# A change to a kernel

A Trainium2 kernel in Tile. Each change is traced through the code before it is run; then its result is given, and at the end why.

## The inputs

From the reference program:

~~~python
D_MODEL = 1024
BATCH = 1
SEQ = 512
DEPTH = 1
PLE_DIM = 256
MLA_HEADS = 8
MLA_NOPE_DIM = 64
MLA_ROPE_DIM = 32
MLA_V_DIM = 64
Q_LORA_RANK = 384
KV_LORA_RANK = 256
SB_HEADS = 8
SB_HEAD_DIM = 64
MLA_WIDTH = MLA_HEADS * MLA_V_DIM
SB_WIDTH = SB_HEADS * SB_HEAD_DIM
MIX_WIDTH = MLA_WIDTH + SB_WIDTH
IN_SPLITS = (Q_LORA_RANK,
             Q_LORA_RANK + KV_LORA_RANK,
             Q_LORA_RANK + KV_LORA_RANK + MLA_ROPE_DIM,
             Q_LORA_RANK + KV_LORA_RANK + MLA_ROPE_DIM + SB_WIDTH,
             Q_LORA_RANK + KV_LORA_RANK + MLA_ROPE_DIM + 2 * SB_WIDTH)
IN_COLS = Q_LORA_RANK + KV_LORA_RANK + MLA_ROPE_DIM + 3 * SB_WIDTH
ROPE_THETA = 10000.0
Q_BLOCK = 128
N_EXPERTS = 32
TOP_K = 4
D_FF = 1024
SWIGLU_LIMIT = 7.0
SWIGLU_ALPHA = 1.702
EXPERT_BLOCK = 128
RMS_EPS = 1e-6
MAX_POS_OFFSET = 4096
kernel_name = "hybrid_mla_stickbreak_moe_ple"
_drawn_inputs = setup_inputs
def setup_inputs(seed: int = 0) -> dict:
    key = jax.random.key(seed)
    ks = jax.random.split(key, 24)
    def nrm(k, shape, scale):
        return jax.random.normal(k, shape, jnp.float32) * scale
    def gain(k, shape):
        return 1.0 + 0.05 * jax.random.normal(k, shape, jnp.float32)
    offsets = jax.random.randint(ks[2], (BATCH, 1), 0, MAX_POS_OFFSET, dtype=jnp.int32)
    positions = offsets + jnp.arange(SEQ, dtype=jnp.int32)[None, :]
    return {
        'x': nrm(ks[0], (BATCH, SEQ, D_MODEL), 1.0),
        'p': nrm(ks[1], (DEPTH, BATCH, SEQ, PLE_DIM), 1.0),
        'positions': positions,
        'w_in': nrm(ks[3], (DEPTH, D_MODEL, IN_COLS), D_MODEL ** -0.5),
        'g_attn': gain(ks[4], (DEPTH, D_MODEL)),
        'g_cq': gain(ks[5], (DEPTH, Q_LORA_RANK)),
        'w_uq': nrm(ks[6], (DEPTH, Q_LORA_RANK, MLA_HEADS * (MLA_NOPE_DIM + MLA_ROPE_DIM)), Q_LORA_RANK ** -0.5),
        'g_ckv': gain(ks[7], (DEPTH, KV_LORA_RANK)),
        'w_ukv': nrm(ks[8], (DEPTH, KV_LORA_RANK, MLA_HEADS * (MLA_NOPE_DIM + MLA_V_DIM)), KV_LORA_RANK ** -0.5),
        'g_out_mla': gain(ks[9], (DEPTH, MLA_WIDTH)),
        'g_out_sb': gain(ks[10], (DEPTH, SB_WIDTH)),
        'w_o': nrm(ks[11], (DEPTH, MIX_WIDTH, D_MODEL), MIX_WIDTH ** -0.5),
        'g_moe': gain(ks[12], (DEPTH, D_MODEL)),
        'w_router': nrm(ks[13], (DEPTH, D_MODEL, N_EXPERTS), D_MODEL ** -0.5),
        'b_router': nrm(ks[14], (DEPTH, N_EXPERTS), 0.01),
        'w_gu': nrm(ks[15], (DEPTH, N_EXPERTS, D_MODEL, 2 * D_FF), D_MODEL ** -0.5),
        'b_gu': nrm(ks[16], (DEPTH, N_EXPERTS, 2 * D_FF), 0.01),
        'w_dn': nrm(ks[17], (DEPTH, N_EXPERTS, D_FF, D_MODEL), D_FF ** -0.5),
        'b_dn': nrm(ks[18], (DEPTH, N_EXPERTS, D_MODEL), 0.01),
        'g_ple': gain(ks[19], (DEPTH, D_MODEL)),
        'w_ple_gate': nrm(ks[20], (DEPTH, D_MODEL, D_MODEL), D_MODEL ** -0.5),
        'w_ple_proj': nrm(ks[21], (DEPTH, PLE_DIM, D_MODEL), PLE_DIM ** -0.5),
        'g_final': gain(ks[22], (D_MODEL,)),
    }
def setup_inputs(seed=0):
    import zlib
    import numpy as np
    out = dict(_drawn_inputs(seed))
    spreads = {}
    factors = {'b_router': 2.859, 'b_gu': 8.0, 'b_dn': 8.0, 'g_ple': 8.0}
    for name, (base, spread) in spreads.items():
        noise = np.random.default_rng([zlib.crc32(name.encode()), seed]).standard_normal(out[name].shape)
        drawn = base * np.exp(spread * noise) if base else spread * noise
        out[name] = __import__('jax').numpy.asarray(drawn.astype(out[name].dtype))
    for name, factor in factors.items():
        out[name] = (out[name] * factor).astype(out[name].dtype)
    return out
~~~

## The kernel

This version passes the check below. Parts that the changes do not touch are left out, as marked.

~~~python
import math
from contextlib import ExitStack
import concourse.bass as bass
import concourse.tile as tile
from concourse import mybir
from concourse.bass import ds
from concourse._compat import with_exitstack
F32 = mybir.dt.float32
F16 = mybir.dt.float16
BF16 = mybir.dt.bfloat16
I32 = mybir.dt.int32
U32 = mybir.dt.uint32
AF = mybir.ActivationFunctionType
OP = mybir.AluOpType
AX = mybir.AxisListType
PSUM = bass.MemoryType.PSUM
P = 128
D = 1024
SEQ = 512
NT = SEQ // P
KD = D // P
NE = 32
TOPK = 4
EPS = 1e-6
SW = 256.0
SX = 16.0
S = SW * SX
# ... lines 28 to 34 left out
RUNS = [(20, 21), (22, 23)]
# ... lines 36 to 39 left out
LAST = len(RUNS) - 1
@with_exitstack
def hybrid_layer(ctx: ExitStack, tc: tile.TileContext, x, p, positions, w_in, g_attn, g_cq, w_uq, g_ckv,
                 w_ukv, g_out_mla, g_out_sb, w_o, g_moe, w_router, b_router, w_gu, b_gu, w_dn, b_dn,
                 g_ple, w_ple_gate, w_ple_proj, g_final, out):
    nc = tc.nc
    V, A, G, PE, SY = nc.vector, nc.scalar, nc.gpsimd, nc.tensor, nc.sync
# ... lines 47 to 53 left out
    ring = ctx.enter_context(tc.tile_pool(name="ring", bufs=1))
    small = ctx.enter_context(tc.tile_pool(name="small", bufs=2))
    s8p = ctx.enter_context(tc.tile_pool(name="s8p", bufs=2, reuse_waits="tile"))
# ... lines 57 to 66 left out
    HL = ring.tile([P, 6, 4096], F16, name="hl")
    turn = {"raw": 0, "hl": 0}
    def raw16(s_, dt=F32):
        t = RAW[:, 2 * s_:2 * s_ + 2].rearrange("p a b -> p (a b)")
        return t if dt is F32 else t.bitcast(dt)
    def hl16(s_=None):
        if s_ is None:
            s_ = turn["hl"] % 2
            turn["hl"] += 1
        return HL[:, 2 * s_:2 * s_ + 2]
    def load(ap, kk, n):
        v = raw16(turn["raw"] % 2)[:, :kk * n].rearrange("p (k n) -> p k n", k=kk)
        turn["raw"] += 1
        if ap is not None:
            SY.dma_start(v, ap)
        return v
    def split_pieces(v, n):
        t = hl16()
        hv, lv = (t[:, q].rearrange("p (k n) -> p k n", k=v.shape[1]) for q in range(2))
        w = v.shape[2] // n
        for m in range(n):
            q = slice(m * w, (m + 1) * w)
            A.activation(hv[:, :, q], v[:, :, q], AF.Copy, scale=SW)
            V.scalar_tensor_tensor(lv[:, :, q], v[:, :, q], SW, hv[:, :, q], op0=OP.mult, op1=OP.subtract)
        return hv, lv
    def split_steps(v, scales, key):
        kk, n = v.shape[1], v.shape[2]
# ... lines 94 to 96 left out
        for k in range(kk):
            A.activation(hv[:, k], v[:, k], AF.Copy, scale=scales[:, k:k + 1])
            V.scalar_tensor_tensor(lv[:, k], v[:, k], scales[:, k:k + 1], hv[:, k], op0=OP.mult, op1=OP.subtract)
            yield 0.6 * n
    def split(v, scales=None):
        kk, n = v.shape[1], v.shape[2]
        t = hl16()
        hv, lv = (t[:, q, :kk * n].rearrange("p (k n) -> p k n", k=kk) for q in range(2))
        if scales is None:
            for k in range(0, kk, -(-kk // 2)):
                q = slice(k, min(kk, k + -(-kk // 2)))
                A.activation(hv[:, q], v[:, q], AF.Copy, scale=SW)
                V.scalar_tensor_tensor(lv[:, q], v[:, q], SW, hv[:, q], op0=OP.mult, op1=OP.subtract)
        else:
            for k in range(kk):
                A.activation(hv[:, k], v[:, k], AF.Copy, scale=scales[:, k:k + 1])
# ... lines 113 to 115 left out
    def kview(ap):
        return ap.rearrange("(k p) f -> p k f", p=P)
    acc = cst.tile([P, NT, D], F32, name="acc")
    xv = x.rearrange("(i p) d -> p i d", p=P)
    for i in range(NT):
        SY.dma_start(acc[:, i], xv[:, i])
    wiv = kview(w_in)
    r_qs = load(None, KD, 512)
    for m in range(4):
        SY.dma_start(r_qs[:, :, m * P:(m + 1) * P], wiv[:, :, 672 + m * P:672 + (m + 1) * P])
# ... lines 126 to 128 left out
    rows, jp, posr = t_[:48, :P], t_[:, P:2 * P], t_[:NT, 2 * P:3 * P]
    r0 = 0
    gcol = {}
    for name, g in (("attn", g_attn), ("cq", g_cq), ("ckv", g_ckv), ("om", g_out_mla), ("os", g_out_sb),
                    ("moe", g_moe), ("ple", g_ple)):
        n = g.shape[1] // P
        A.dma_start(rows[r0:r0 + n], g[0].rearrange("(k p) -> k p", p=P))
# ... lines 136 to 139 left out
    V.tensor_scalar(identf, jp, 0.0, None, op0=OP.is_equal)
# ... lines 141 to 145 left out
    V.tensor_scalar(cmask, jp, 0.0, NEG, op0=OP.is_gt, op1=OP.mult)
    smask = ap_.tile([P, P], BF16, name="smask")
    V.tensor_scalar(smask, jp, 0.0, NEG, op0=OP.is_le, op1=OP.mult)
# ... lines 149 to 154 left out
    before = cst.tile([P, P], F16, name="before")
    V.tensor_scalar(before, jp, 0.0, None, op0=OP.is_gt)
    slots = cst.tile([P, P], F16, name="slots")
    G.iota(slots, pattern=[[1, P]], base=-SHIFT, channel_multiplier=0, allow_small_or_imprecise_dtypes=True)
# ... lines 159 to 169 left out
    def rstd_of(ss, n, mul=1.0, name="rs"):
        w = ss.shape[1]
# ... lines 172 to 177 left out
    def hl(hi, lo, src, scale):
        A.activation(hi, src, AF.Copy, scale=scale)
        V.scalar_tensor_tensor(lo, src, scale, hi, op0=OP.mult, op1=OP.subtract)
    def mm3(ps, ah, al, bh, bl, first, last):
        PE.matmul(ps, ah, bh, start=first, stop=False, skip_group_check=True)
        PE.matmul(ps, ah, bl, start=False, stop=False, skip_group_check=True)
        PE.matmul(ps, al, bh, start=False, stop=last, skip_group_check=True)
# ... lines 185 to 189 left out
    PE.transpose(gps[:, :r0], rows[:r0], identf[:r0, :r0])
# ... lines 191 to 221 left out
    junk = cst.tile([P, D], BF16, name="junk")
    epsc = cst.tile([P, 1], F32, name="epsc")
    V.memset(epsc, EPS)
    xs2 = [s8p.tile([P, 2, D], F32, name="xs", tag="s8") for _ in range(2)]
    xs = [xs2[i // 2][:, i % 2] for i in range(NT)]
    for i in range(NT):
        ss = small.tile([P, 1], F32, name="ss", bufs=4)
        A.activation(junk, acc[:, i], AF.Square, accum_out=ss)
        sq_ = A.activation(ss, ss, AF.Sqrt, scale=1.0 / D, bias=epsc)
# ... lines 231 to 239 left out
        ps = mmp("xtp")
# ... lines 241 to 243 left out
    sqh = s8p.tile([P, 8, SEQ], F16, name="sqh", tag="s8")
    sql = s8p.tile([P, 8, SEQ], F16, name="sql", tag="s8")
    def sb_unit(w, off, m, scale):
        ps = mmp()
# ... lines 248 to 250 left out
        hl(sqh[:, off + m], sql[:, off + m], ps, scale / S)
    def tok_proj(ps, ah, al, w, c0, c1):
        kk = w[0].shape[1]
        for k in range(kk):
            mm3(ps, ah[:, k], al[:, k], w[0][:, k, c0:c1], w[1][:, k, c0:c1], k == 0, k == kk - 1)
    def tok_steps(ps, ah, al, w, c0, c1):
        kk = w[0].shape[1]
        for k in range(kk):
            mm3(ps, ah[:, k], al[:, k], w[0][:, k, c0:c1], w[1][:, k, c0:c1], k == 0, k == kk - 1)
            yield 1.26 * (c1 - c0)
    def tk(t, i):
        return t[:, :, i * P:(i + 1) * P]
    t_ = raw16(3, F16).rearrange("p (a b) -> p a b", b=512)
    vsh, vsl, cqh, cql = t_[:, :4], t_[:, 4:8], t_[:, 8:11], t_[:, 11:14]
    def vs_unit(i, w):
        ps = mmp()
        tok_proj(ps, tk(uTh, i), tk(uTl, i), w, 0, 512)
        hl(vsh[:, i], vsl[:, i], ps, SX / S)
# ... lines 269 to 273 left out
    def c_unit(i, w, n, nr, th, tl):
        ps = mmp()
        yield from tok_steps(ps[:, :n + nr], tk(uTh, i), tk(uTl, i), w, 0, n + nr)
# ... lines 277 to 279 left out
        A.activation(cs[:, :n], ps[:, :n], AF.Copy, scale=1.0 / S)
        A.activation(junk[:, :n], ps[:, :n], AF.Square, scale=1.0 / S, accum_out=ss)
        r = rstd_of(ss, n)
        V.tensor_scalar(cs[:, :n], cs[:, :n], r, None, op0=OP.mult)
        if nr:
            V.tensor_scalar(kr[:, i], ps[:, n:n + nr], 1.0 / S, None, op0=OP.mult)
            rope(kr[:, i:i + 1], i, 1)
        def rest():
# ... lines 288 to 290 left out
            hl(tk(th, i), tk(tl, i), tp[:, :n].rearrange("p (k t) -> p k t", t=P), SX)
        later[i, n] = rest
# ... lines 293 to 298 left out
        V.tensor_tensor(t1, x2, sb, op=OP.mult)
        V.tensor_tensor(t2, x1, sb, op=OP.mult)
        V.tensor_tensor(x1, x1, cb, op=OP.mult)
        V.tensor_tensor(x2, x2, cb, op=OP.mult)
        V.tensor_tensor(x1, x1, t1, op=OP.subtract)
        V.tensor_tensor(x2, x2, t2, op=OP.add)
    wrt = ap_.tile([P, KD, NE], F32, name="wrt")
    SY.dma_start(wrt, kview(w_router[0]))
    brt = ap_.tile([P, NE], F32, name="brt")
    SY.dma_start(brt, b_router.to_broadcast([P, NE]))
# ... lines 309 to 312 left out
    btab = rm.tile([64, 2 * D], F16, name="btab")
# ... lines 314 to 325 left out
        V.tensor_reduce(ecol, t96, axis=AX.X, op=OP.add)
        V.memset(permbd, 0.0)
        V.tensor_tensor(st256, identf[:64, 0:2], identf[:64, 32:34], op=OP.add)
        V.tensor_scalar(st256, st256, SW, None, op0=OP.mult)
        V.tensor_tensor(wrt, wrt, gc("moe").rearrange("p (k o) -> p k o", o=1).to_broadcast([P, KD, NE]), op=OP.mult)
        V.tensor_scalar(brt, brt, SX, None, op0=OP.mult)
    def bias_l():
        later["bgr"] = load(None, 1, 2 * D)[:, 0]
        for q in range(2):
            SY.dma_start(later["bgr"][q * 32:(q + 1) * 32], b_gu)
    def bias_w():
        b = later["bgr"]
        for c in range(0, 2 * D, 512):
            t = ap_.tile([P, 512], F16, name="bth", tag="t16h", bufs=T16)[32:64]
            A.activation(btab[0:32, c:c + 512], b[0:32, c:c + 512], AF.Copy, scale=SX)
            A.activation(t, b[32:64, c:c + 512], AF.Copy, scale=SX)
            V.scalar_tensor_tensor(btab[32:64, c:c + 512], b[32:64, c:c + 512], SX, t, op0=OP.mult, op1=OP.subtract)
            yield 300
# ... lines 344 to 354 left out
    def kv_unit(i):
        t = ap_.tile([P, 8, 96], F32, name="kt", tag="qkt", bufs=2)
        V.tensor_copy(t[:, :, 64:], kr[:, i:i + 1].to_broadcast([P, 8, 32]))
        for hg in range(2):
            ps = mmp()
            yield from tok_steps(ps, tk(ckh, i), tk(ckl, i), wq["kv"], hg * 512, (hg + 1) * 512)
            v = ps.rearrange("p (h c) -> p h c", h=4)
            A.activation(t[:, hg * 4:(hg + 1) * 4, :64], v[:, :, :64], AF.Copy, scale=1.0 / S)
            vh = vmh[:, i, hg * 256:(hg + 1) * 256].rearrange("p (h c) -> p h c", h=4)
            vl = vml[:, i, hg * 256:(hg + 1) * 256].rearrange("p (h c) -> p h c", h=4)
            hl(vh, vl, v[:, :, 64:], SX / S)
        later["k", i] = lambda: head_transposes(t, tk(kT[0][:96], i), tk(kT[1][:96], i))
    qT = [hl16(2)[:, q].rearrange("p (h t) -> p h t", h=8) for q in range(2)]
    def q_unit(i):
        t = ap_.tile([P, 8, 96], F32, name="qt", tag="qkt", bufs=2)
        for hg in range(2):
            ps = mmp()
            yield from tok_steps(ps[:, :384], tk(cqh, i), tk(cql, i), wq["q"], hg * 384, (hg + 1) * 384)
            A.activation(t[:, hg * 4:(hg + 1) * 4], ps[:, :384].rearrange("p (h c) -> p h c", h=4), AF.Copy,
                         scale=1.0 / S)
        rope(t[:, :, 64:], i, 8)
        later["q", i] = lambda: head_transposes(t, tk(qT[0][:96], i), tk(qT[1][:96], i))
# ... lines 377 to 379 left out
    def sb_stages(i, hs, o):
# ... lines 381 to 398 left out
        def soft():
# ... lines 400 to 402 left out
            A.activation(t, t, AF.Exp, scale=-1.0)
# ... lines 404 to 409 left out
        def sums():
            for n in range(len(hs)):
                for j in range(i + 1):
                    for jj in range(j, i + 1):
                        for s_ in st["s"]:
                            PE.matmul(blk(st["z"], n, j), ntri if jj == j else nones, blk(s_, n, jj), start=False,
                                      stop=jj == i, skip_group_check=True)
        def probs():
# ... lines 418 to 420 left out
            A.activation(ah[:, :w], t, AF.Copy, scale=1024.0)
# ... lines 422 to 429 left out
        return scores, soft, sums, probs, pv
    mla_scale = 96 ** -0.5
    def mla_stages(i, hs, o, rsum):
# ... lines 433 to 435 left out
        def scores():
            qh, ql = (tk(t_, i) for t_ in qT)
# ... lines 438 to 443 left out
        def soft():
# ... lines 445 to 450 left out
            for m, h in enumerate(hs):
                A.activation(pt[:, m * n:(m + 1) * n], ps[:, m * n:(m + 1) * n], AF.Exp, scale=sc,
# ... lines 453 to 457 left out
        def parts():
# ... lines 459 to 467 left out
        return scores, soft, transposes, parts, pv
    def units(i):
        g = {3: 1, 2: 1, 1: 2, 0: 4}[i]
        if g > 1:
            return [list(range(a + b, a + b + 2 * g, 2)) for b in range(0, 8, 2 * g) for a in range(2)]
# ... lines 473 to 475 left out
    def fill(ns):
        while dense and ns > 0:
            d = dense[0]
            if callable(d):
                dense.pop(0)
# ... lines 481 to 485 left out
            except StopIteration:
                dense.pop(0)
# ... lines 488 to 496 left out
    def group_out(i, g):
        ps = acco.pop((i, g))
        o = ap_.tile([P, 512], F32, name="o", tag="qkt", bufs=2)
        if g == 0:
            rsum = rs_t.pop(i)
# ... lines 502 to 506 left out
        else:
            A.activation(o, ps.rearrange("p h d -> p (h d)"), AF.Copy, scale=1.0 / (1024.0 * SX))
# ... lines 509 to 511 left out
        V.tensor_scalar(o, o, r, None, op0=OP.mult)
# ... lines 513 to 522 left out
    def wo_unit(i, n):
        ps = mmp()
        yield from tok_steps(ps, *mT[i], wq["o", n], 0, 512)
        V.scalar_tensor_tensor(acc[:, i, n * 512:(n + 1) * 512], ps, 1.0 / S, acc[:, i, n * 512:(n + 1) * 512],
                               op0=OP.mult, op1=OP.add)
    def route_half(i, q, st, last=False):
# ... lines 529 to 536 left out
        if q:
# ... lines 538 to 540 left out
            G.tensor_scalar(r, r, 1.0 / D, EPS, op0=OP.mult, op1=OP.add)
            G.tensor_tensor(r, r, mhalf[:, :1], op=OP.pow)
        else:
            A.activation(st[q], tp, AF.Copy)
# ... lines 545 to 547 left out
    def route(i):
        st = {}
        route_half(i, 0, st)
        yield 450
        route_half(i, 1, st)
        yield 450
        ps = mmp("lps")
# ... lines 555 to 557 left out
        yield 900
        top()
        yield 50
    def beside(main, side):
        for n, m in enumerate(c for g in main for c in g):
            yield m
            if n % 4 == 3 and side is not None:
# ... lines 565 to 567 left out
                else:
                    yield c
        if side is not None:
            yield from side
    def route_top(i, ps):
# ... lines 573 to 587 left out
        def rest():
# ... lines 589 to 593 left out
            A.activation(ex, lg, AF.Exp, scale=1.0 / SX, bias=nmx)
            V.tensor_tensor(ex, ex, M16[:, i], op=OP.mult)
            gs = small.tile([P, 1], F32, name="gs")
            V.tensor_reduce(gs, ex, axis=AX.X, op=OP.add)
            V.reciprocal(gs, gs)
            V.tensor_scalar(gs, gs, SX, None, op0=OP.mult)
            hl(X3[:, i, 0], X3[:, i, 1], ex, gs)
        return rest
    def u_parts(i, q):
        c = slice(q * 512, (q + 1) * 512)
        un = tmp32()
        V.scalar_tensor_tensor(un, acc[:, i, c], rmoe[:, i:i + 1], gmb[:, c], op0=OP.mult, op1=OP.mult)
        hl(uhl[0][:, i, c], uhl[1][:, i, c], un, SX)
    def run_ticks(ticks):
        n = len(ticks)
        for k in range(n + 2):
            now, ns, pre = ticks[k] if k < n else ([], FLUSH, None)
            prev = ticks[k - 1][0] if 0 < k <= n else []
            old = ticks[k - 2][0] if k >= 2 else []
            if pre is not None:
                pre()
            fill(ns / 2)
            for u, _ in now:
                u[0]()
            for u, _ in now:
                u[1]()
            fill(ns / 2)
            for u, _ in prev:
                u[2]()
            for u, _ in prev:
                u[3]()
            for u, end in old:
                u[4]()
                if end is not None:
                    end()
    later = {}
    def piece_cols(whole):
        return [c + 256 * h for c in ((0, 512, D, D + 512) if whole else (0, D, 512, D + 512)) for h in range(2)]
    def chunk_views(reg, whole=False):
        if isinstance(reg, int):
            gu, dn = w_gu[reg], w_dn[reg]
        else:
            gu = w_gu[ds(reg, 1)].rearrange("o d f -> (o d) f")
            dn = w_dn[ds(reg, 1)].rearrange("o d f -> (o d) f")
        gv, dv = kview(gu), kview(dn)
        r = []
        for c0 in piece_cols(whole):
            r.append(gv[:, :, c0:c0 + 256])
        for q in range(4):
            r.append(dv[:, 2 * q:2 * q + 2])
        return r
    wpv = kview(w_ple_gate[0])
    views = {"t": [kview(w_ple_proj[0]), p.rearrange("(i p) d -> p i d", p=P)]
             + [wpv[:, :, n * 256:(n + 1) * 256] for n in range(4)]}
    jobs = []
    for n_, us in enumerate(RUNS):
        jobs += {LAST - 1: [("t", 0), ("t", 1)], LAST: [("t", q) for q in range(2, 6)]}.get(n_, [])
        jobs += [(s_, q) for s_ in us for q in range(8)] + [(s_, q) for q in range(8, 12) for s_ in us]
    rawfree, hlfree, raws, parts, kept = [], [], {}, {}, []
    nld, nsp = 0, 0
    order = rm.tile([1, NE], I32, name="order")
    def native(j):
        return j[0] != "t" and j[1] >= 12 - NATIVE[CAPS[j[0]]]
    def raw_slot(s_, ap):
        v = RAW[:, s_, :ap.shape[1] * ap.shape[2]].rearrange("p (a b) -> p a b", a=ap.shape[1])
        SY.dma_start(v, ap)
        return v
    def issue():
        nonlocal nld
        while rawfree and len(kept) < later.get("keep", 0):
            kept.append(rawfree.pop(0))
        while nld < len(jobs) and rawfree and (jobs[nld][0] in (0, 1) or "order" in later):
            s_, q = jobs[nld]
            if s_ not in views:
                views[s_] = chunk_views(s_ if s_ < 2 else SY.value_load(order[0:1, s_:s_ + 1], min_val=0,
                                                                       max_val=NE - 1), CAPS[s_] <= 64)
            f = rawfree.pop(0)
            raws[s_, q] = f, raw_slot(f, views[s_][q])
            nld += 1
    def split_p(v, t):
        pT = [t[:, q * D:(q + 1) * D].rearrange("p (k t) -> p k t", k=2) for q in range(2)]
        for k in range(2):
            ps = later["pg"]("ptp")
            for i in range(NT):
                PE.transpose(ps[:, i * P:(i + 1) * P], v[:, i, k * P:(k + 1) * P], identf)
            hl(pT[0][:, k], pT[1][:, k], ps, SX)
        return pT
# ... lines 681 to 687 stand in the diff
                    return
                f, v = raws.pop(j)
                h = hlfree.pop(0)
                t = HL[:, h]
                if j == ("t", 1):
                    parts[j] = h, split_p(v, t)
                else:
                    w = [t[:, q * 2048:(q + 1) * 2048].rearrange("p (a b) -> p a b", a=v.shape[1]) for q in range(2)]
                    hl(w[0], w[1], v, SW)
                    parts[j] = h, w
                rawfree.append(f)
            nsp += 1
            issue()
    def take(j):
        advance(jobs.index(j) + AHEAD)
        assert j in parts or native(j) and j in raws, j
        return parts[j] if j in parts else (None, raws[j][1])
    def done(j):
        if j in parts:
            hlfree.append(parts.pop(j)[0])
        else:
            rawfree.append(raws.pop(j)[0])
        issue()
    FLUSH = 2600
    w_qs = split_pieces(r_qs, 4)
    r_ks = load(wiv[:, :, 1184:1696], KD, 512)
    for m in range(4):
        sb_unit(w_qs, 0, m, 0.5)
    w_ks = split(r_ks)
    r_vs = load(wiv[:, :, 1696:2208], KD, 512)
    for m in range(4):
        sb_unit(w_ks, 4, m, 0.25)
    w_vs = split(r_vs)
    r_cq = load(wiv[:, :, 0:384], KD, 384)
    for i in range(NT):
        vs_unit(i, w_vs)
    w_cq = split(r_cq)
    r_ckv = load(wiv[:, :, 384:672], KD, 288)
    def ckv_w():
        later["w"] = split(r_ckv)
        later["r_uq"] = load(kview(w_uq), 3, 768)
    def ukv_w():
        wq["kv"] = split(later["r_ukv"], gc("ckv", gw))
    def uq_w():
        wq["q"] = split(later["r_uq"], gc("cq", gw))
    def ukv_l():
        later["r_ukv"] = load(kview(w_ukv), 2, 1024)
    def ckv_unit(i):
        yield from c_unit(i, later["w"], 256, 32, ckh, ckl)
    def call(*key):
        dense.append(lambda: later.pop(key)())
    for i in range(NT):
        dense.append(c_unit(i, w_cq, 384, 0, cqh, cql))
        if i == 1:
            dense.append(ckv_w)
# ... lines 743 to 762 left out
    def zipped(a, b, ns, end, pre=None):
        n = max(len(a), len(b))
        r = []
        for k in range(n):
            us = a[k * len(a) // n:(k + 1) * len(a) // n] + b[k * len(b) // n:(k + 1) * len(b) // n]
            us = [(u, None) for u in us]
            if k == n - 1:
                us[-1] = (us[-1][0], end)
            r.append((us, ns, None if k else pre))
        return r
    def wo_load(n):
        later["r_wo", n] = load(kview(w_o)[:, :, n * 512:(n + 1) * 512], KD, 512)
    def wo_split(n):
        yield from split_steps(later["r_wo", n], gw[:, gcol["om"][0]:gcol["om"][0] + 8], ("o", n))
    def first_end():
        rest1[3] = group_out(3, 1)
    def first_pre():
# ... lines 780 to 782 left out
        SY.dma_start(gmb[:, :D], g_moe[0:1].to_broadcast([P, D]))
# ... lines 784 to 794 left out
    def tile_end(i):
        rest0 = group_out(i, 0)
        fill(1e9)
        rest1.pop(i)()
        if i:
            rest1[i - 1] = group_out(i - 1, 1)
        if i == 3:
            dense.append(wo_split(1))
            dense.append(lambda: rawfree.extend(range(4)) or issue())
        if i == 1:
            dense.append(lambda: rawfree.extend((6, 7)) or issue())
            uhl.extend(s8p.tile([P, NT, D], F16, name=n_, tag="s8") for n_ in ("uh", "ul"))
        if i:
            dense.append(rest0)
            dense.append(beside([wo_unit(i, 0), wo_unit(i, 1)], routes.pop()))
            routes.append(route(i))
            if i == 1:
                dense.extend(lambda q=q: u_parts(3, q) for q in range(2))
        else:
            later["rest0"] = rest0
# ... lines 815 to 821 left out
    later.pop("rest0")()
    rawfree.extend((4, 5))
    hlfree.extend((4, 5))
    advance(1)
    st = {}
    dense.append(beside([wo_unit(0, 0)], routes.pop()))
    dense.extend(lambda q=q: u_parts(2, q) for q in range(2))
    dense.append(lambda: route_half(0, 0, st, True))
    dense.append(wo_unit(0, 1))
    dense.extend(lambda q=q: u_parts(1, q) for q in range(2))
    fill(1e9)
    route_half(0, 1, st, True)
    ps = pz.tile([P, 512], F32, name="lps", tag="s")
# ... lines 835 to 841 left out
    moe = ExitStack()
    mp = mk = moe.enter_context(tc.tile_pool(name="moe", bufs=1, reuse_waits="tile"))
    ph_ = moe.enter_context(tc.tile_pool(name="ph", bufs=4, space=PSUM, reuse_waits="tile"))
    py_ = moe.enter_context(tc.tile_pool(name="py", bufs=2, space=PSUM, reuse_waits="tile"))
    pg_ = moe.enter_context(tc.tile_pool(name="pg", bufs=2, space=PSUM, reuse_waits="tile"))
    uh, ul = uhl
    hlfree.extend(range(4))
    def pg(name="pg"):
        return pg_.tile([P, 512], F32, name=name, tag="pg")
    later["pg"] = pg
# ... lines 852 to 858 left out
    def sort_keys():
        M3 = mk.tile([P, NT, 3, NE], F16, name="M3")
        V.tensor_copy(M3, M16.rearrange("p i (o e) -> p i o e", o=1).to_broadcast([P, NT, 3, NE]))
        cps = pg()
# ... lines 863 to 875 left out
        V.tensor_scalar(gtm, krow, kcol, None, op0=OP.is_gt)
        V.tensor_reduce(rank, gtm, axis=AX.X, op=OP.add)
        V.tensor_scalar(perm1, slotf[:96, :NE], rank, None, op0=OP.is_equal)
        later["rank"] = rank
    def sort_order():
        sps = pg()
# ... lines 882 to 884 left out
        later["order"] = True
        V.tensor_copy(srt.rearrange("p a s -> p (a s)"), sps[:, :2 * NE])
    def sort_perms():
        rank = later["rank"]
# ... lines 889 to 892 left out
    def sort_cols():
        xps = pg_.tile([P, 1024], F16, name="xps", tag="pg")
# ... lines 895 to 897 left out
    def sort_perm():
        xs_ps = pg()
# ... lines 900 to 908 left out
    def over_blocks():
        caps = mk.tile([P, NE], F32, name="caps")
        s0 = 0
        while s0 < NE:
            s1 = s0
            while s1 < NE and CAPS[s1] == CAPS[s0]:
# ... lines 915 to 921 left out
        V.tensor_scalar(nb, over, 0.0, None, op0=OP.is_gt)
# ... lines 923 to 928 left out
        V.tensor_tensor_scan(cb, nb, zr, 0.0, op0=OP.add, op1=OP.add)
        V.tensor_copy(tot, cb[0:1, NE - 1:NE])
        bpos = mk.tile([P, 1], F32, name="bpos")
        V.tensor_scalar(tb, cb, pcol, None, op0=OP.is_le)
        V.tensor_reduce(bpos, tb, axis=AX.X, op=OP.add)
# ... lines 934 to 936 left out
        V.tensor_tensor(fs, cb, nb, op=OP.subtract)
# ... lines 938 to 941 left out
        V.tensor_tensor(tb, boh, fs, op=OP.mult)
        V.tensor_reduce(binfo[:, 2:3], tb, axis=AX.X, op=OP.add)
        V.scalar_tensor_tensor(binfo[:, 2:3], pcol, 128.0, binfo[:, 2:3], op0=OP.mult, op1=OP.add)
    def over_rows():
        bps = pg()
# ... lines 947 to 951 left out
    bdr = [mp.tile([P, 512], F32, name="bdr", tag="yh", bufs=4)[:64] for _ in range(2)]
# ... lines 953 to 955 left out
    bdh, bdl = (mp.tile([P, D], F16, name="bd", tag="yl", bufs=4)[:64] for _ in range(2))
# ... lines 957 to 959 left out
    def bias_down(tiles):
        for i in tiles:
            for n in range(2):
                ps = pg()
                for q, b_ in enumerate((bdh, bdl)):
                    PE.matmul(ps, XT[:64, i], b_[:, n * 512:(n + 1) * 512], start=q == 0, stop=q == 1)
                V.scalar_tensor_tensor(acc[:, i, n * 512:(n + 1) * 512], ps, 1.0 / S,
# ... lines 967 to 974 left out
    def gather(oh, gate, c, n=1, parts=True, mid=None):
        if parts:
# ... lines 977 to 979 left out
        for h in range(2 if parts else 1):
            us = (uhl[h],) if parts else uhl
            for q in range(2):
                ps = pg()
                for k in range(4):
                    for j, u_ in enumerate(us):
                        for i in range(NT):
                            PE.matmul(ps[:, k * c:(k + 1) * c], u_[:, i, (q * 4 + k) * P:(q * 4 + k + 1) * P],
                                      oh[:, i, :c], start=i == 0 and j == 0, stop=i == NT - 1 and j == len(us) - 1)
                A.activation((xT[:, h] if parts else xT)[:, q * 4:(q + 1) * 4, :c],
                             ps[:, :4 * c].rearrange("p (k c) -> p k c", k=4), AF.Copy, scale=1.0 if parts else SW)
            if mid is not None and not h:
                mid()
        ps = pg()
        for i in range(NT):
            PE.matmul(ps[:c, 0:2 * n], oh[:, i, :c], gate(i), start=i == 0, stop=i == NT - 1)
        gcl = mp.tile([P, 1], F32, name="gcl", bufs=2)
# ... lines 997 to 999 left out
        for a in range(n):
            r = slice(a * w, (a + 1) * w)
            V.tensor_tensor(gcl[r], t4[r, a:a + 1], t4[r, n + a:n + a + 1], op=OP.add)
        tp = pg_.tile([P, 1024], F16, name="ohT_ps", tag="pg")
        for i in range(NT):
            PE.transpose(tp[:c, i * P:(i + 1) * P], oh[:, i, :c], ident)
        ohT = mp.tile([P, SEQ], F16, name="ohT", bufs=5)
        A.activation(ohT[:c], tp[:c, :SEQ], AF.Copy)
        return xT, gcl, ohT
    def up(get, put, xT, x0, brow, qs, c):
        cols = piece_cols(len(qs) > 4)
        hs, n = [], len(qs) * c
        for a in range(2):
            ps = ph_.tile([P, 512], F32, name="hps", tag="ph")
            for m in range(len(qs)):
                q = qs[a * len(qs) // 2 + m // 2]
                if m % 2 == 0:
                    slot, w = get(q)
# ... lines 1018 to 1021 left out
                for k in range(KD):
                    if slot is None:
# ... lines 1024 to 1036 left out
        V.tensor_scalar(glu[:, :n], hs[0], 1.0 / S, 7.0, op0=OP.mult, op1=OP.min)
        A.activation(glu[:, :n], glu[:, :n], AF.Gelu_apprx_sigmoid)
        V.tensor_scalar(ln[:, :n], hs[1], 7.0 * S, -7.0 * S, op0=OP.min, op1=OP.max)
        V.scalar_tensor_tensor(ln[:, :n], ln[:, :n], S, glu[:, :n], op0=OP.add, op1=OP.mult)
        return ln[:, :n].rearrange("p (m c) -> p m c", c=c)
    def down(y, get, put, acts, c):
        split_acts = {}
        for q in range(4):
            slot, w = get(8 + q)
            j = q // 2
            if slot is not None and j not in split_acts:
                t = mp.tile([P, 2, 4, P], F16, name="acts", bufs=2)
                split_acts[j] = [t[:, b, :, :c] for b in range(2)]
                hl(*split_acts[j], acts[j], SX / S)
            for m in range(q % 2 * 2, q % 2 * 2 + 2):
                for n in range(2):
                    first, end = q == 0 and m == 0, q == 3 and m == 3
                    cols = slice(n * 512, (n + 1) * 512)
                    if slot is None:
# ... lines 1056 to 1061 left out
    def down2(y, get, put, acts):
        for q in range(4):
            ws = [get(e, 8 + q)[1] for e in range(2)]
            for m in range(2):
                for n in range(2):
                    for e in range(2):
                        PE.matmul(y[n][e * 64:(e + 1) * 64], acts[e][:, 2 * q + m], ws[e][:, m, n * 512:(n + 1) * 512],
                                  start=q + m == 0, stop=q + m == 4, skip_group_check=True)
            for e in range(2):
                put(e, 8 + q)
    def y_out(y, gcl, c):
        yh = mp.tile([P, D], F16, name="yh", tag="yh", bufs=4)
        yl = mp.tile([P, D], F16, name="yl", tag="yl", bufs=4)
        for n in range(2):
            s_ = slice(n * 512, (n + 1) * 512)
            A.activation(yh[:c, s_], y[n][:c], AF.Copy, scale=gcl[:c])
            V.scalar_tensor_tensor(yl[:c, s_], y[n][:c], gcl[:c], yh[:c, s_], op0=OP.mult, op1=OP.subtract)
        return yh, yl
    def combine(group):
        last = len(group) - 1
        for i in range(NT):
            for n in range(2):
                ps = pg()
                for e, (yh, yl, ohT, c) in enumerate(group):
                    for q, y_ in enumerate((yh, yl)):
                        PE.matmul(ps, ohT[:c, i * P:(i + 1) * P], y_[:c, n * 512:(n + 1) * 512],
                                  start=e == 0 and q == 0, stop=e == last and q == 1)
                V.scalar_tensor_tensor(acc[:, i, n * 512:(n + 1) * 512], ps, 1.0 / SX,
                                       acc[:, i, n * 512:(n + 1) * 512], op0=OP.mult, op1=OP.add)
                yield 1
    sums = []
    def step(n=1):
        while sums and n:
            if next(sums[0], 0) == 0:
                sums.pop(0)
            else:
                n -= 1
    def over_count():
        later["over"] = nc.values_load(tot[0:1, 0:1], min_val=0, max_val=MAXBLK)
    def overflow():
        with tc.For_i(0, later["over"], 1) as b:
            vs = chunk_views(SY.value_load(bint[0:1, 1, ds(b, 1)], min_val=0, max_val=NE - 1))
            rp = V.value_load(bint[0:1, 0, ds(b, 1)], min_val=0, max_val=NE - 1)
            xc = mp.tile([P, NT, 1], F32, name="xc")
            V.tensor_copy(xc, XP[:, :, ds(rp, 1)])
            st = mp.tile([P, 1], F32, name="st")
            V.tensor_copy(st, bstart[:, ds(b, 1)])
            V.tensor_scalar(xc, xc, st, None, op0=OP.subtract)
            gt = mp.tile([P, NT, 2], F16, name="gt")
            for q in range(2):
                V.tensor_copy(gt[:, :, q:q + 1], XS[:, :, q, ds(rp, 1)])
            br = mp.tile([64, 1], F16, name="br")
            V.tensor_copy(br, perm256[:, ds(rp, 1)])
            xT, gcl, ohT = gather(onehots(xc, P), lambda i: gt[:, i], P, parts=False)
            def get(q):
                v = HL[:, hlfree[q % len(hlfree)]].bitcast(F32).rearrange("p (a b) -> p a b", a=vs[q].shape[1])
                SY.dma_start(v, vs[q])
                return None, v
            def put(q):
                pass
# ... lines 1122 to 1129 stand in the diff
        oh = onehots(pos[:, :, s_:s_ + n], n * CAPS[s_], n)
        if between is not None:
            between()
        return gather(oh, lambda i: X_[:, i, 0:2, s_:s_ + n], n * CAPS[s_], n, mid=mid)
    def at(ns_, k):
        for f in extra.pop((ns_, k), ()):
            f()
    def proj():
        wp, (pTh, pTl) = take(("t", 0))[1], take(("t", 1))[1]
        for i in range(NT):
            for n in range(2):
                ps = pg()
                tok_proj(ps, tk(pTh, i), tk(pTl, i), wp, n * 512, (n + 1) * 512)
                A.activation(pp_[i][:, n * 512:(n + 1) * 512], ps, AF.Copy, scale=1.0 / S)
                yield 1
        done(("t", 0))
        done(("t", 1))
    def places():
        assert len(kept) == 4
        a, b, c, d = (RAW[:, f] for f in kept)
        for t in (a, b):
            pp_.extend(t[:, q * D:(q + 1) * D] for q in range(2))
        nonlocal gpb, gfb
        gpb, gfb = c[:, :D], c[:, D:]
        SY.dma_start(gpb, g_ple[0:1].to_broadcast([P, D]))
        SY.dma_start(gfb, g_final.rearrange("(o d) -> o d", o=1).to_broadcast([P, D]))
        gts.extend(d.bitcast(F16)[:, q * 2048:(q + 1) * 2048].rearrange("p (b k t) -> p b k t", b=2, k=KD)
                   for q in range(2))
        sums.append(proj())
    pp_, gts, part = [], [], []
    gpb = gfb = None
    def gate_norm(i):
        ss = small.tile([P, 1], F32, name="ss", bufs=4)
        A.activation(junk, acc[:, i], AF.Square, accum_out=ss)
        r = rstd_of(ss, D)
        ri = mp.tile([P, 1], F32, name="ri", bufs=2)
        V.tensor_scalar(ri, r, S, None, op0=OP.mult)
        V.reciprocal(ri, ri)
        hh = mp.tile([P, D], F16, name="hh", tag="yh", bufs=4)
        hw = mp.tile([P, D], F16, name="hw", tag="yl", bufs=4)
        for n in range(2):
            c = slice(n * 512, (n + 1) * 512)
            t = mp.tile([P, 512], F32, name="hs", tag="acts", bufs=2)
            V.scalar_tensor_tensor(t, acc[:, i, c], r, gpb[:, c], op0=OP.mult, op1=OP.mult)
            hl(hh[:, c], hw[:, c], t, SX)
        return ri, hh, hw
    def gate_turn(i, hh, hw):
        for b, t in enumerate((hh, hw)):
            ps = pg_.tile([P, 1024], F16, name="htp", tag="pg")
            for k in range(KD):
                PE.transpose(ps[:, k * P:(k + 1) * P], t[:, k * P:(k + 1) * P], ident)
            o = gts[i % 2][:, b].rearrange("p k t -> p (k t)")
            if b:
                V.tensor_copy(o, ps)
            else:
                A.activation(o, ps, AF.Copy)
    def gate_part():
        for q in range(2):
            t = s8p.tile([P, 2, D], F32, name="part", tag="s8")
            part.extend(t[:, a] for a in range(2))
        nx = gate_norm(0)
        gate_turn(0, *nx[1:])
        for i in range(NT):
            ri = nx[0]
            if i + 1 < NT:
                nx = gate_norm(i + 1)
            for n in range(2):
                ps = pg()
                for h in range(2):
                    w = parts["t", 2 + 2 * n + h][1]
                    for k in range(KD):
                        mm3(ps[:, h * 256:(h + 1) * 256], gts[i % 2][:, 0, k], gts[i % 2][:, 1, k], w[0][:, k], w[1][:, k],
                            k == 0, k == KD - 1)
                        if k % 4 == 3:
                            yield 1
                A.activation(part[i][:, n * 512:(n + 1) * 512], ps, AF.Copy, scale=ri)
                if not n and i + 1 < NT:
                    gate_turn(i + 1, *nx[1:])
    def late_turn(y, gcl, new):
        ys = [mp.tile([P, 512], F32, name="ys", tag="glu", bufs=2) for _ in range(2)]
        yT = mp.tile([P, 2, KD, P], F16, name="yT", tag="xT", bufs=2)
        for n in range(2):
            V.scalar_tensor_tensor(ys[n], y[n], gcl, gpb[:, n * 512:(n + 1) * 512], op0=OP.mult, op1=OP.mult)
        rows = y_out(y, gcl, P)
        for q in range(2):
            ps = new()
            for k in range(4):
                PE.transpose(ps[:, k * P:(k + 1) * P], ys[q][:, k * P:(k + 1) * P], identf)
            hl(yT[:, 0, q * 4:(q + 1) * 4], yT[:, 1, q * 4:(q + 1) * 4], ps.rearrange("p (k t) -> p k t", k=4), 1.0)
        return rows, yT
    def late_product(n, yT, z, new):
        ps = new()
        for h in range(2):
# ... lines 1223 to 1230 stand in the diff
    def late_sum(i, n, z, ohT, new):
        c = slice(n * 512, (n + 1) * 512)
        ps = new()
        for q in range(2):
            PE.matmul(ps, ohT[:, i * P:(i + 1) * P], z[q][:, c], start=q == 0, stop=q == 1)
        V.scalar_tensor_tensor(part[i][:, c], ps, 1.0 / SX, part[i][:, c], op0=OP.mult, op1=OP.add)
    extra = {(LAST - 1, 1): [places], (0, 0): [sort_perms], (0, 1): [sort_cols], (0, 2): [sort_perm, bias_parts],
             (0, 3): [over_blocks], (3, 0): [over_count], (1, 0): [over_rows, lambda: bias_down((0, 1))], (1, 1): [lambda: bias_down((2, 3))]}
    group = []
    nxt = prep(RUNS[0], lambda: (sort_keys(), advance(1)), lambda: (sort_order(), issue()))
    at(0, 0)
    for ns_, us in enumerate(RUNS):
        c = CAPS[us[0]]
        xT, gcl, ohT = nxt
        if ns_ == LAST - 2:
# ... lines 1246 to 1256 stand in the diff
        def get(e, q):
            return take((us[e], q))
        def put(e, q):
            done((us[e], q))
        for j in range(2):
            if len(us) > 1:
                acts.append(up(lambda q: get(j, q), lambda q: put(j, q), xT, j * c, perm[:, us[j]:us[j] + 1], range(8), c))
            else:
                acts.append(up(lambda q: get(0, q), lambda q: put(0, q), xT, 0, perm[:, us[0]:us[0] + 1],
                               range(4 * j, 4 * j + 4), c))
            at(ns_, j + 1)
        if ns_ + 1 < len(RUNS):
            nxt = prep(RUNS[ns_ + 1])
        y = [py_.tile([P, 512], F32, name="y", tag="py") for _ in range(2)]
        if ns_ == LAST:
            step(99)
        if len(us) > 1:
            down2(y, get, put, acts)
        else:
            down(y, lambda q: get(0, q), lambda q: put(0, q), acts, c)
        at(ns_, 3)
        if ns_ == LAST:
            break
        group.append(y_out(y, gcl, c * len(us)) + (ohT, c * len(us)))
        if len(group) == GROUP or ns_ + 3 >= len(RUNS):
            step(99)
            sums.append(combine(group))
            group = []
        at(ns_ + 1, 0)
# ... lines 1286 to 1295 stand in the diff
        A.activation(junk, acc[:, i], AF.Square, accum_out=ss)
# ... lines 1297 to 1308 stand in the diff
        V.tensor_tensor(h, h, g, op=OP.add)
        A.activation(junk[:, :512], h, AF.Square, accum_out=fs[:, i, n:n + 1])
    for i in range(NT):
        gate_rest(i, 0)
    for i in range(NT):
        gate_rest(i, 1)
        G.tensor_tensor(fs[:, i, 0:1], fs[:, i, 0:1], fs[:, i, 1:2], op=OP.add)
        r = rstd_of(fs[:, i, 0:1], D)
        for n in range(2):
            c = slice(n * 512, (n + 1) * 512)
            V.scalar_tensor_tensor(acc[:, i, c], acc[:, i, c], r, gfb[:, c], op0=OP.mult, op1=OP.mult)
            SY.dma_start(ov[:, i, c], acc[:, i, c])
    moe.close()
_INS = ['x', 'p', 'positions', 'w_in', 'g_attn', 'g_cq', 'w_uq', 'g_ckv', 'w_ukv', 'g_out_mla', 'g_out_sb', 'w_o',
        'g_moe', 'w_router', 'b_router', 'w_gu', 'b_gu', 'w_dn', 'b_dn', 'g_ple', 'w_ple_gate', 'w_ple_proj',
        'g_final']
_OUTS = [((1, 512, 1024), 'float32')]
def kernel(**inputs):
    import numpy as _np
    import concourse.bacc as _bacc
    import concourse.tile as _tile
    from concourse import mybir as _mybir
    from concourse.bass_utils import run_bass_kernel_spmd as _run
    nc = _bacc.Bacc("TRN2", target_bir_lowering=False, num_devices=1)
    arrays, args = {}, []
    for name in _INS:
        a = _np.ascontiguousarray(inputs[name])
        arrays[f"in_{name}_dram"] = a
        args.append(nc.dram_tensor(f"in_{name}_dram", a.shape, _mybir.dt.from_np(a.dtype), kind="ExternalInput").ap())
    for i, (shape, dtype) in enumerate(_OUTS):
        dt = _mybir.dt.from_np(_np.dtype(dtype))
        args.append(nc.dram_tensor(f"out_{i}_dram", shape, dt, kind="ExternalOutput").ap())
    with _tile.TileContext(nc) as tc:
        hybrid_layer(tc, *args)
    r = _run(nc, [arrays], core_ids=[0])
    got = tuple(r.results[0][f"out_{i}_dram"] for i in range(len(_OUTS)))
    return got[0]
~~~

## The check

Each version is built for the chip and then run in the instruction-level simulator with its race detector on. The run must end, and the outputs must be finite and agree with the reference within bounds. A version can fail by a data race, a semaphore race, a deadlock, NaN or inf, wrong values, a read of memory that it has not written, or a refusal by the build. The simulator fills memory that was never written with NaN and refuses most reads of bytes that still belong to an earlier tile. Tile gives a tile its slot at its first write; tiles of one tag take their slots in the order in which the code first writes them, while other ready work may be reordered; a deadlock over slots is found when the kernel is built. The race detector takes semaphore waits and drains, with what follows from them, as order. Queue order serves between TensorE's matmuls and transposes, except in the row-tile case below; on another engine it does not order a compute instruction's write after an earlier compute instruction's read, whatever the distance. It also counts as data races, when nothing orders them, two engines on one PSUM bank and 32-partition quadrant, reads included; two matmuls from different row tiles of one tiling mode into one bank and quadrant; and two Pool instructions in which different Q7 cores both read or both write the same 16 partitions, the cores being counted from each operand's start partition. A wait on an engine's compute instruction covers its earlier compute instructions. Most reads of SBUF or PSUM bytes last written under another tensor's name are refused, padding included.

## Change 1, to the kernel above

~~~diff
--- before.py
+++ after.py
@@ -681,7 +681,7 @@
     def advance(upto):
         nonlocal nsp
         issue()
-        while nsp <= min(upto, later.get("limit", len(jobs) - 1)):
+        while nsp <= min(upto, len(jobs) - 1):
             j = jobs[nsp]
             if not native(j):
                 if j not in raws or not hlfree:
@@ -1122,8 +1122,7 @@
             acts = [up(get, put, xT, 0, br, range(4 * j, 4 * j + 4), P) for j in range(2)]
             y = [py_.tile([P, 512], F32, name="y", tag="py") for _ in range(2)]
             down(y, get, put, acts, P)
-            for _ in combine([y_out(y, gcl, P) + (ohT, P)]):
-                pass
+            late(y, gcl, ohT)
     def prep(us, between=None, mid=None):
         n, s_ = len(us), us[0]
         pos, X_ = (posf, X3) if s_ < 2 else (XP, XS)
@@ -1223,8 +1222,6 @@
             w = parts["t", 2 + 2 * n + h][1]
             for k in range(KD):
                 mm3(ps[:, h * 256:(h + 1) * 256], yT[:, 0, k], yT[:, 1, k], w[0][:, k], w[1][:, k], k == 0, k == KD - 1)
-                if k % 4 == 3:
-                    yield 1
         hl(*(t[:, n * 512:(n + 1) * 512] for t in z), ps, 1.0 / SW)
     def late_z():
         return [mp.tile([P, D], F16, name="z" + t[1], tag=t, bufs=4) for t in ("yh", "yl")]
@@ -1246,11 +1243,8 @@
             later["keep"] = 2
         if ns_ == LAST - 1:
             later["keep"] = 4
-            later["limit"] = jobs.index(("t", 5))
         if ns_ == LAST:
             step(99)
-            overflow()
-            later.pop("limit")
             sums.append(gate_part())
         perm = st256 if us[0] < 2 else perm256
         acts = []
@@ -1286,10 +1280,18 @@
     assert not extra
     def hps():
         return ph_.tile([P, 512], F32, name="hps", tag="ph")
-    rows, yT = late_turn(y, gcl, hps)
-    z = late_z()
-    list(late_product(0, yT, z, hps))
-    list(combine([rows + (ohT, P)]))
+    def late(y, gcl, ohT):
+        rows, yT = late_turn(y, gcl, hps)
+        z = late_z()
+        late_product(0, yT, z, hps)
+        for _ in combine([rows + (ohT, P)]):
+            pass
+        late_product(1, yT, z, hps)
+        for i in range(NT):
+            for n in range(2):
+                late_sum(i, n, z, ohT, hps)
+    late(y, gcl, ohT)
+    overflow()
     rf = []
     for i in range(NT):
         ss = small.tile([P, 1], F32, name="ss", bufs=4)
@@ -1297,12 +1299,10 @@
         rf.append(mp.tile([P, 1], F32, name="rf", bufs=NT))
         G.tensor_scalar(rf[i], ss, 1.0 / D, EPS, op0=OP.mult, op1=OP.add)
         G.tensor_tensor(rf[i], rf[i], mhalf[:, :1], op=OP.pow)
-    list(late_product(1, yT, z, hps))
     ov = out.rearrange("(i p) d -> p i d", p=P)
     fs = mp.tile([P, NT, 2], F32, name="fs")
     def gate_rest(i, n):
         c = slice(n * 512, (n + 1) * 512)
-        late_sum(i, n, z, ohT, hps)
         g, h = part[i][:, c], acc[:, i, c]
         A.activation(g, g, AF.Sigmoid, scale=rf[i])
         V.tensor_tensor(g, g, pp_[i][:, c], op=OP.mult)
~~~

### Trace

1. The hunks in order.
- `advance`: the bound `later["limit"]` goes, so splits into `HL` slots run up to `upto`.
- `overflow`: `combine` is replaced by `late(y, gcl, ohT)` inside the `For_i` body. It touches tags `ph`, `pg`, `yh`, `yl`, `glu`, `xT`, and `part`, `acc`, `gpb`, `parts["t", 2..5]`.
- `late_product`: the `yield` goes, so it becomes a plain function.
- Run loop: `limit` is neither set nor popped, and `overflow()` leaves the start of run LAST.
- New `late`: turn, product 0, combine, product 1, eight `late_sum` calls. It is called once for the last run, then `overflow()` follows.
- The old `late_product(1, ...)` and the `late_sum` in `gate_rest` go.

2. Python order. `late` is defined before `overflow()` is called, and `hps`, `late_z`, `late_sum` exist by then. No `list(late_product(...))` remains, and `late` calls it directly, which suits a function without `yield`. No `later.pop("limit")` remains. The asserts in `take` can only gain from a wider `advance`: more jobs are split early, and `done` returns slots at the same places.

3. Which `HL` slots does the loop write? `get` uses `HL[:, hlfree[q % len(hlfree)]]`. `HL` has 6 slots: (4, 5) and `range(4)` are handed to `hlfree`. At the new call site every expert job has passed `done`, and so have ("t", 0) and ("t", 1) at the end of `proj`. No printed line calls `done` on ("t", 2..5), so four slots stay in `parts` and two are in `hlfree`. The loop alternates two slots: q=0 takes slot a, q=1 slot b, q=11 slot b. Each slot is 4096 F16 = 8192 bytes = 2048 F32, which fits 8×256 for up pieces and 2×1024 for down pieces. Could the DMA overwrite the gate weights that `late_product` reads? `w = parts["t", 2 + 2 * n + h][1]` gives jobs 2, 3, 4, 5, whose slots were popped by `h = hlfree.pop(0)` and never returned, so the two sets are disjoint. In program order the DMA for q follows the matmuls of q−2 and precedes those of q; all are accesses to the one tile `hl`, tracked by Tile.

4. Removing the limit. It kept expert splits from emptying `hlfree` before the old `overflow()`. With the call moved to the end, an empty `hlfree` earlier only makes `advance` return at `not hlfree`. Does `gate_part` still find its weights? It reads `parts["t", 2..5]` when stepped. Jobs run in index order, the "t" jobs precede run LAST's expert jobs, and the old limit was `jobs.index(("t", 5))`, so those four jobs are split no later than before. Lines 28 to 34, with `AHEAD`, `NATIVE` and `CAPS`, are left out. Two-expert runs use `[1]` of `get` directly as the weight in `down2`, which is unchanged.

5. The arithmetic. Before, overflow rows entered `acc` ahead of `gate_part`, whose `gate_norm` reads `acc`. Now `gate_part` sees `acc` without them. `part` holds `ps * ri` with `ri = 1/(r*S)`, and `ps` = (acc·r·g·SX)(W·SW), so `part` = (acc·g)W with no norm, linear in `acc`. For each overflow block `late_turn` forms `ys = y * gcl * gpb`, `late_product` multiplies by the gate weights, and `late_sum` scatters through `ohT` with `1.0 / SX` into `part`. `combine` adds the same rows into `acc`. `gcl` comes from `gt`, a copy of `XS`, which is the same source `prep` uses for sorted experts. `y` comes from `down` with `slot is None`; its lines 1056 to 1061 are left out. The old line passed `y_out(y, gcl, P)` to `combine` with the same 1/SX, so `y * gcl` has the same scale in both callers. Unused rows have zero columns in the one-hots, so they scatter zero. `rf` is computed after `overflow()` from the full `acc`, and `gate_rest` applies `scale=rf[i]` to the full `part`. The sum agrees with the old one.

6. Moved reads. `part` is written by `A.activation(part[i][...], ps, AF.Copy, scale=ri)` in `gate_part`, drained by `step(99)` before `down2`: 4×2×2×2 = 32 yields, under 99. `gpb` is written by the DMA in `places` at run LAST−1. `ohT` inside the loop is written on all 128 rows since c = P. `z` halves are written by `hl` for n=0 and n=1 before any `late_sum`, which come after both. `late_sum(i, 1)` used to come after `gate_rest(i, 0)`; it touches columns 512:1024 only and now precedes both sigmoids.

7. PSUM slots in the loop body, tag `ph`, 4 bufs. `up` twice takes 4 tiles, each released after the `glu` and `ln` reads. `late_turn` takes 2, the products 2, `late_sum` 8. Each is written by TensorE and emptied by ScalarE or VectorE before the fourth one after it is needed, with no reader that depends on a later `ph` tile. Tag `py`, 2 bufs: the outer `y` has its last reads in the outer `late_turn`, before the loop, so the inner `y` finds both free. Tag `pg`: `combine` as before. In `late_product` the two groups share a bank, h=0 finishing before h=1 starts; the Trainium skill, "PSUM — Partial Sum Buffer", states that `first_mm` clears bits and leaves data, so columns 0:256 survive. `hl` reads `ps` from ScalarE and then VectorE, and the second reads `hi`, which orders them on that bank.

8. SBUF tags in the loop body. Tag `glu`, 2 bufs: `ys` takes both. Can `ys` block on a tile that still waits for it? The allocation of `glu` and `ln` (lines 1024 to 1036) is left out. `glu` is read last in `up` and `ln` is read last by `down`'s matmuls, and `ys` is first written from `y` after those. Tag `xT`, 2 bufs: inner `xT` (if of that tag, lines 977 to 979 left out) and `yT`, two at most; the outer ones are read last before the loop. Tags `yh`, `yl`, 4 bufs: `rows` and `z` take two each. The shapes are those of the outer call, so no tag grows.

9. Loop edges. Trip 0 reads `part` and `acc` after the outer `late_sum` and `combine` writes; later trips follow the back edge, which drains and barriers by default. With zero trips, `rf` and `gate_rest` follow the outer writes directly. Tiles `part`, `ring` and `acc` live across the loop and are accessed through tracked patterns. The VectorE `late_sum` updates now sit next to each other on disjoint slices, each with one PSUM input and one SBUF input.

10. Weighing. No certain fault was found. The riskiest new access is the loop's weight DMA into `HL` beside the gate weights read in the same trip, closed by `h = hlfree.pop(0)` with no `done` for jobs ("t", 2..5). A slot deadlock in the larger loop body ranks next and steps 7 and 8 found no cycle in the printed lines. The version is expected to build and pass.

Verdict before the run: it passes the check (chance of passing: 80 in 100).

### Result

The version deadlocked.

~~~text
DeadlockException: Deadlock detected!
Tile ri_22244 (needed by I-22245, InstTensorScalarPtr from kernel.py::1165) is waiting for a slot of tag 'ri' (without tag= or offset=, a tile's tag is its name) of pool 'moe' (bufs=2); all of that tag's slots are held by ri_21846, ri_21884.
Tile part_21839 (needed by I-22052, InstActivation from kernel.py::1204) is waiting for a slot of tag 's8' of pool 's8p' (bufs=2); all of that tag's slots are held by uh_3472, ul_3473.
Tile pg_22257 (needed by I-22258, InstMatmult from kernel.py::182) is waiting for a slot of tag 'pg' (without tag= or offset=, a tile's tag is its name) of pool 'pg' (bufs=2); all of that tag's slots are held by pg_21897, pg_22073.
Tile hps_23449 (needed by I-23450, InstMatmult from kernel.py::1232) is waiting for a slot of tag 'ph' of pool 'ph' (bufs=4); all of that tag's slots are held by hps_23433, hps_23437, hps_23441, hps_23445.
If the tiles on a line above must be live at the same time, raise bufs= for their tag or give some of them another tag.
  line 1341, in kernel: with _tile.TileContext(nc) as tc:
~~~

## Trying a fix

The message says `part_21839` needs a slot of tag `s8` in pool `s8p`, `bufs=2`, while `uh_3472` and `ul_3473` hold both. `gate_part` allocates the two `part` tiles in run LAST, and `down2` and `late` follow its steps. The change moved `overflow()` behind them, and its `gather(..., parts=False)` still reads both tiles of `uhl`. Their release therefore waits for a loop that itself updates `part`, which waits for that release. The waits on `ri_22244`, `pg_22257` and `hps_23449` follow from the missing `part`. A repair must free both `s8` slots before `gate_part` and still give the loop the tokens. Two more buffers would cost 16 KiB per partition. Parking both tiles in DRAM and reloading them into `RAW` slots, idle once every job is done, needs no SBUF and keeps the late overflow.

~~~diff
--- before.py
+++ after.py
@@ -846,4 +846,6 @@
     pg_ = moe.enter_context(tc.tile_pool(name="pg", bufs=2, space=PSUM, reuse_waits="tile"))
     uh, ul = uhl
+    park = moe.enter_context(tc.tile_pool(name="park", bufs=1, space=bass.MemoryType.DRAM))
+    parked = [park.tile([P, NT, D], F16, name=n_) for n_ in ("uhd", "uld")]
     hlfree.extend(range(4))
     def pg(name="pg"):
@@ -1246,4 +1248,6 @@
         if ns_ == LAST:
             step(99)
+            for d_, u_ in zip(parked, uhl):
+                SY.dma_start(d_[:], u_[:])
             sums.append(gate_part())
         perm = st256 if us[0] < 2 else perm256
@@ -1292,4 +1296,7 @@
                 late_sum(i, n, z, ohT, hps)
     late(y, gcl, ohT)
+    uhl[:] = [RAW[:, f].bitcast(F16).rearrange("p (i d) -> p i d", i=NT) for f in rawfree[:2]]
+    for d_, u_ in zip(parked, uhl):
+        SY.dma_start(u_, d_[:])
     overflow()
     rf = []
~~~

The last printed reads of `uh` and `ul` become the two parking DMAs, which precede `gate_part` and follow the gather of run LAST, so `part` gets its slots. Each `RAW` slot holds 2048 F32, exactly the 4096 F16 of `[P, NT, D]`, and four slots are free then, apart from `kept`. The new risks are how the DRAM pool takes such a tile and a second slot cycle or register limit in the larger loop body; neither is apparent in the printed lines. Chance of passing: 74 in 100.

The patched version passed the check.

The run confirms that with `uh` and `ul` parked in DRAM before `gate_part` and reloaded into `RAW`, the build finds no cycle and the check passes; the patched version was not run on a chip. The patch cures the fault for the check and keeps the late overflow. It adds four DMAs, made even with zero trips. Whether the loop makes a trip on these inputs depends on `CAPS`, which is in the left-out lines, so the pass alone does not show the reloaded tiles in use. The size of `RAW` is in left-out lines too. The cause's "must free both `s8` slots" is too strong: `part` could also have been placed outside tag `s8`.

## Why change 1 failed

The rule that decides the case: when all slots of its tag are held, as the message shows here, a tile waits until a tile that holds one of them has had its last access.

In the passing kernel `overflow()` stood before `sums.append(gate_part())`. All reads of `uhl` in `gather` then came ahead of the first write of `part`, so the two pairs of tiles on tag `s8` were never live together.

On a chip. The build stops while the instructions are being ordered, so no program exists and nothing reaches a chip.

The trace in hindsight. No step visited tag `s8`. Step 8 counted `glu`, `xT`, `yh` and `yl`, tags allocated inside the loop body, and skipped long-lived tiles whose last read moved. Step 6 says "`part` is written by `A.activation(part[i][...], ps, AF.Copy, scale=ri)` in `gate_part`", and step 9 says "Tiles `part`, `ring` and `acc` live across the loop". Both assumed that `part` gets a slot. Step 1 lists what `late` touches, but not what the rest of the moved `overflow` reads, `uhl` among it.

Step 7 says that each `ph` tile is emptied before the fourth one after it is needed. That is false for `late_sum`: its VectorE reader updates `part`, which has no slot, and the message shows four `hps` tiles stuck. `ring` in step 9 is a pool, and its tiles are `RAW` and `HL`. The count of 32 yields in step 6 is right. Step 5's arithmetic was not run on the failing version. The patched version keeps it and passed, which tests the overflow blocks only if the loop makes a trip. Step 10 is false in expecting the version to build: it ranked the weight DMA into `HL` first and looked for a slot deadlock in the loop body, while the cycle runs between `gate_part` and the loop.

To carry over. When a block is moved later, list every tile it reads, including through helpers, and for each tile's tag count the tiles that are now live together against `bufs`. If they are more than `bufs`, a later tile of that tag closes a cycle when the moved block's reads of the earlier tiles need it, directly or through work that must come first.
